# A change to a kernel

A Trainium2 kernel in Tile for eight cores. Each change is traced through the code before it is run; then its result is given, and at the end why.

## The inputs

From the reference program:

~~~python
D_MODEL = 1024
BATCH = 1
SEQ = 4096
DEPTH = 1
MEM_LEN = 256
EPS = 1e-6
LRU_WIDTH = D_MODEL
LRU_HEADS = 8
LRU_HEAD_DIM = LRU_WIDTH // LRU_HEADS
CONV_WIDTH = 4
LRU_C = 8.0
GLA_HEADS = 4
GLA_DV = D_MODEL // 8
GLA_DK = GLA_DV // 2
GLA_V_WIDTH = GLA_HEADS * GLA_DV
GLA_K_WIDTH = GLA_HEADS * GLA_DK
GLA_RANK = 16
GLA_TAU = 16.0
GLA_CHUNK = 64
XA_HEADS = 4
XA_HEAD_DIM = D_MODEL // 8
XA_WIDTH = XA_HEADS * XA_HEAD_DIM
MIX_WIDTH = LRU_WIDTH + GLA_V_WIDTH + XA_WIDTH
IN_SIZES = (LRU_WIDTH, GLA_K_WIDTH, GLA_K_WIDTH, GLA_V_WIDTH, GLA_RANK, XA_WIDTH, MIX_WIDTH)
IN_WIDTH = LRU_WIDTH + 2 * GLA_K_WIDTH + GLA_V_WIDTH + GLA_RANK + XA_WIDTH + MIX_WIDTH
kernel_name = "hybrid_rglru_gla_memxattn_parallel_heads"
_first_inputs = setup_float32
_narrow_inputs = setup_float32
~~~

The reference program's inputs, by name, type and shape, before any split over the cores:

~~~text
x: bfloat16 [1, 4096, 1024]
mem: bfloat16 [1, 256, 1024]
norm_g: bfloat16 [1, 1024]
mem_norm_g: bfloat16 [1, 1024]
w_in: bfloat16 [1, 1024, 4624]
conv_w: bfloat16 [1, 4, 1024]
conv_b: bfloat16 [1, 1024]
lru_w_a: bfloat16 [1, 8, 128, 128]
lru_b_a: bfloat16 [1, 8, 128]
lru_w_i: bfloat16 [1, 8, 128, 128]
lru_b_i: bfloat16 [1, 8, 128]
lru_lambda: bfloat16 [1, 1024]
gla_w_g2: bfloat16 [1, 16, 256]
gla_b_g: bfloat16 [1, 256]
gla_norm_g: bfloat16 [1, 512]
w_mem_kv: bfloat16 [1, 1024, 1024]
w_out: bfloat16 [1, 2048, 1024]
final_norm_g: bfloat16 [1024]
~~~

## The kernel

This version passes the check below. Parts that the changes do not touch are left out, as marked.

~~~python
import contextlib
import numpy as np
import concourse.bass as bass
from concourse import mybir
from concourse.libnrt import PhysicalAddress, get_dma_mask_from_physical, logical_to_physical_core_id
ACT = mybir.ActivationFunctionType
ALU = mybir.AluOpType
AX = mybir.AxisListType
F32 = mybir.dt.float32
F32R = mybir.dt.float32r
BF16 = mybir.dt.bfloat16
F16 = mybir.dt.float16
U8 = mybir.dt.uint8
ALL = ("core_a", "core_b", "hbm")
GROUPS = [list(range(8))]
T = 512
NB = 4
EPS = 1e-6
def input_shard_spec():
    return {"x": (None, ALL, None), "w_mem_kv": (None, None, ALL)}
def _tables():
    import ml_dtypes
    ident = np.eye(128, dtype=np.float32)
    j = np.arange(128)[:, None]
    i = np.arange(128)[None, :]
    cm = np.tile((j <= i).astype(np.uint8)[:, None, :], (1, 4, 1)).reshape(128, 512)
    sm = np.ones((128, 512), np.float32)
    sm[:, ::128] = 0.0
    rk = np.zeros((8, 128, 88), np.float32)
    for p in range(8):
        rk[p, :, p] = 1.0
        if p > 0:
            rk[p, :, 8 + p - 1] = 1.0
        rk[p, :, 16:24] = (np.arange(8) < p)
        for r in range(8):
            for r2 in range(8):
                rk[p, :, 24 + r * 8 + r2] = 1.0 if r < r2 < p else 0.0
    return ident.astype(ml_dtypes.bfloat16), ident.astype(np.float16), cm, sm, rk
def kernel(tc, ins, outs):
    nc = tc.nc
    es = contextlib.ExitStack()
    with es:
        E = mybir.EngineType
        es.enter_context(tc.manual_schedule(engines={E.PE, E.Activation, E.DVE}))
        _body(tc, nc, es, ins, outs[0])
def _to_rank0(tc, cc, sems, dst, src, entry):
    for arm in tc.SwitchCoreId([mybir.EngineType.Pool], n=128):
        rank = arm.logical % 8
# ... lines 49 to 55 left out
        else:
            if entry:
                cc.wait_entry_barrier(synchronizes=[])
            inc = sum(bin(get_dma_mask_from_physical(g, group[0])).count("1") for g in group[1:])
            for n, sem in enumerate(sems):
                cc.wait_inc(sem, inc, acquire=[dst(n)[:, 1:8]])
def _body(tc, nc, es, ins, out):
    ident_d, identh_d, cm_d, sm_d, rk_d = [nc.inline_tensor(a, name=f"tab{i}") for i, a in enumerate(_tables())]
    cst = es.enter_context(tc.sbuf_pool(name="cst", bufs=1))
    ps = es.enter_context(tc.psum_pool(name="ps", bufs=1))
    wpool = es.enter_context(tc.sbuf_pool(name="wp", bufs=5))
    wk = es.enter_context(tc.sbuf_pool(name="wk", bufs=2))
    lru_cm = tc.sbuf_pool(name="lru", bufs=1)
    lru = lru_cm.__enter__()
    early_cm = tc.sbuf_pool(name="early", bufs=1)
    early = early_cm.__enter__()
    def pt(shape, dt, tag, name):
        return ps.tile(shape, dt, tag=tag, bufs=4, name=name)
    xs = wpool.tile([128, NB, 1024], BF16, tag="w", name="xs")
    xv = ins["x"][0].rearrange("(b p) d -> p b d", p=128)
    win = ins["w_in"][0].rearrange("(k p) n -> p k n", p=128)
    wu = [wpool.tile([128, 8, 512], BF16, tag="w", name="w0")]
    for piece in ("x0", "w0", "x1", "w1", "w2", "w3", "x2", "x3"):
        i = int(piece[1])
        if piece[0] == "x":
            nc.sync.dma_start(out=xs[:, i, :], in_=xv[:, i, :])
        else:
            nc.sync.dma_start(out=wu[0][:, 2 * i:2 * i + 2, :], in_=win[:, 2 * i:2 * i + 2, 0:512])
    eps_t = cst.tile([128, 1], F32, name="eps_t")
    nc.vector.memset(eps_t[:], EPS)
    warm = cst.tile([128, 1], F32, name="warm")
    nc.scalar.activation(warm[:], eps_t[:], ACT.Sqrt)
    ngr = cst.tile([8, 128], BF16, name="ngr")
    nc.scalar.dma_start(out=ngr[:], in_=ins["norm_g"][:].rearrange("o (k p) -> (o k) p", p=128))
    identh = cst.tile([128, 128], F16, name="identh")
    nc.scalar.dma_start(out=identh[:], in_=identh_d[:])
    ident = cst.tile([128, 128], BF16, name="ident")
    nc.scalar.dma_start(out=ident[:], in_=ident_d[:])
    wg2 = cst.tile([128, 256], BF16, name="wg2")
    nc.vector.memset(wg2[:], 0.0)
    def load_w(c0, n, parts=1):
        t = wpool.tile([128, 8, n], BF16, tag="w", name=f"w{c0}")
        s = n // parts
        for i in range(parts):
            nc.sync.dma_start(out=t[:, :, i * s:(i + 1) * s], in_=win[:, :, c0 + i * s:c0 + (i + 1) * s])
        return t
    memx = wpool.tile([128, 2, 1024], BF16, tag="w", name="memx")
    nc.sync.dma_start(out=memx[:], in_=ins["mem"][0].rearrange("(b p) d -> p b d", p=128))
    for i in range(4):
        nc.sync.dma_start(out=wg2[32 * i:32 * i + 16, :], in_=ins["gla_w_g2"][0])
    wu.append(load_w(512, 512))
    wa = cst.tile([128, 8, 128], BF16, name="wa")
    wi = cst.tile([128, 8, 128], BF16, name="wi")
    nc.sync.dma_start(out=wa[:], in_=ins["lru_w_a"][0].rearrange("h i j -> i h j"))
    nc.sync.dma_start(out=wi[:], in_=ins["lru_w_i"][0].rearrange("h i j -> i h j"))
    wkv = cst.tile([128, 8, 128], BF16, name="wkv")
    nc.sync.dma_start(out=wkv[:], in_=ins["w_mem_kv"][0].rearrange("(k p) n -> p k n", p=128))
    wgl = cst.tile([128, 8, 32], BF16, name="wgl")
    nc.gpsimd.memset(wgl[:], 0.0)
    prow = [cst.tile([48, 128], BF16, name=f"prow{i}") for i in range(2)]
    PO = {}
    r0 = 0
    def prm(name, ap, n):
        nonlocal r0
        nc.gpsimd.dma_start(out=prow[r0 // 48][r0 % 48:r0 % 48 + n, :], in_=ap)
        PO[name] = r0
        r0 += n
    prm("mg", ins["mem_norm_g"][:].rearrange("o (k p) -> (o k) p", p=128), 8)
    prm("cb", ins["conv_b"][:].rearrange("o (k p) -> (o k) p", p=128), 8)
    prm("cw", ins["conv_w"][0].rearrange("w (k p) -> (w k) p", p=128), 32)
    nc.gpsimd.dma_start(out=wgl[:, :, 0:16], in_=win[:, :, 2048:2064])
    prm("ba", ins["lru_b_a"][0], 8)
    prm("bi", ins["lru_b_i"][0], 8)
    prm("lam", ins["lru_lambda"][:].rearrange("o (k p) -> (o k) p", p=128), 8)
    prm("bg", ins["gla_b_g"][:].rearrange("o (k p) -> (o k) p", p=128), 2)
    prm("gn", ins["gla_norm_g"][:].rearrange("o (k p) -> (o k) p", p=128), 4)
    ka = cst.tile([128, 8, T], BF16, tag="ka", name="ka")
    kdz, att = ka[:, 0:4, :], ka[:, 4:8, :]
    nc.gpsimd.memset(kdz, 0.0)
    nc.gpsimd.memset(att, 0.0)
    sm = cst.tile([128, 512], F32, name="sm")
    nc.gpsimd.dma_start(out=sm[:], in_=sm_d[:])
    pid = nc.gpsimd.partition_id()
    rk = cst.tile([128, 88], F32, name="rk")
    nc.gpsimd.dma_start(out=rk[:], in_=rk_d[bass.ds(pid, 1), :, :].rearrange("o p f -> (o p) f"))
    cm = cst.tile([128, 512], U8, name="cm")
    nc.sync.dma_start(out=cm[:], in_=cm_d[:])
    wqk = load_w(1024, 512)
    wv = load_w(1536, 512)
    wgx = load_w(2064, 512)
    fng = cst.tile([128, 1024], BF16, name="fng")
    nc.sync.dma_start(out=fng[:], in_=ins["final_norm_g"][:].partition_broadcast(128))
    fnr = cst.tile([8, 128], BF16, name="fnr")
    nc.sync.dma_start(out=fnr[:], in_=ins["final_norm_g"][:].rearrange("(k p) -> k p", p=128))
    ones = cst.tile([128, 1], BF16, name="ones")
    nc.vector.memset(ones[:], 1.0)
    mhalf = cst.tile([128, 16], F32, name="mhalf")
    nc.vector.memset(mhalf[:], -0.5)
    sz = cst.tile([128, 4, 2, 128], BF16, name="sz")
    gam = cst.tile([128, 8], F32, name="gam")
    def rstd_of(ss, n):
        rs = wk.tile([128, 1], F32, tag="rs", bufs=4, name="rs")
        nc.scalar.activation(rs[:], ss, ACT.Sqrt, bias=eps_t[:], scale=1.0 / n)
        return rs
    def sumsq(src):
        junk = early.tile([128, 1024], BF16, tag="junk", bufs=1, name="junk")
        ss = wk.tile([128, 1], F32, tag="ss", bufs=4, name="ss")
        nc.scalar.activation(junk[:], src, ACT.Square, accum_out=ss[:])
        return rstd_of(ss[:], 1024)
    def scaled(src, rs):
        rr = wk.tile([128, 1], F32, tag="rr", bufs=8, name="rr")
        nc.vector.reciprocal(rr[:], rs[:])
        h = early.tile([128, 1024], F16, tag="h", bufs=2, name="h")
        nc.vector.tensor_scalar(h[:], src, rr[:], None, ALU.mult)
        return h
    def h_T(h):
        tp = pt([128, 8, 128], F16, "aux", "tp")
        for k in range(8):
            nc.tensor.transpose(tp[:, k, :], h[:, k * 128:(k + 1) * 128], identh[:])
        return tp
    def g_evac(tp, g, dst):
        g = g.unsqueeze(2).to_broadcast([128, 8, 128])
        nc.vector.tensor_tensor(dst, tp[:], g, ALU.mult)
    hT = cst.tile([128, 8, T], F16, tag="hT", name="hT")
    mT = early.tile([128, 8, 256], F16, name="mT")
    glr = cst.tile([128, T], BF16, name="glr")
    pu = [pt([128, T], F32, "mm", "pu") for _ in range(4)]
    def x_diag(rs):
        dg = early.tile([128, 128], F16, tag="dg", bufs=2, name="dg")
        rr = wk.tile([128, 1], F32, tag="rr", bufs=8, name="rr")
        nc.vector.reciprocal(rr[:], rs[:])
        nc.vector.tensor_scalar(dg[:], identh[:], rr[:], None, ALU.mult)
        return dg
    def x_T(b, dg):
        for hf in range(2):
            tp = pt([128, 4, 128], F32, "aux", "tp")
            for k in range(4):
                nc.tensor.matmul(tp[:, k, :], lhsT=xs[:, b, (4 * hf + k) * 128:(4 * hf + k + 1) * 128], rhs=dg[:], start=True, stop=True)
            tps[b, hf] = tp
    def x_evac(b, hfs=(0, 1)):
        for hf in hfs:
            g = gam[:, 4 * hf:4 * hf + 4].unsqueeze(2).to_broadcast([128, 4, 128])
            nc.vector.tensor_tensor(hT[:, 4 * hf:4 * hf + 4, b * 128:(b + 1) * 128], tps[b, hf][:], g, ALU.mult)
    def u_q(b, *ms, ks=range(8)):
        sl = slice(128 * b, 128 * b + 128)
        for m in ms:
            for k in ks:
                nc.tensor.matmul(pu[m][:, sl], lhsT=wu[0][:, k, m * 128:(m + 1) * 128], rhs=hT[:, k, sl],
                                 start=(k == 0), stop=(k == 7))
    par = cst.tile([128, 48], F32, name="par")
    srcs = [(xs[:, b, :], gam[:], hT[:, :, b * 128:(b + 1) * 128]) for b in range(NB)]
    srcs += [(memx[:, b, :], par[:, 0:8], mT[:, :, b * 128:(b + 1) * 128]) for b in range(2)]
    tps = {}
    wz = cst.tile([128, T], BF16, name="wz")
    nc.vector.memset(wz[:], 0.0)
    def warm_pe(n):
        for _ in range(n):
            nc.tensor.matmul(pu[3][:], lhsT=wz[:, 0:128], rhs=wz[:], start=True, stop=True)
    par2 = cst.tile([128, 30], F32, name="par2")
    def params(i, dst):
        n = dst.shape[1]
        pp = pt([128, n], F32, "aux", "pp")
        nc.tensor.matmul(pp[:], lhsT=prow[i][0:n, :], rhs=identh[0:n, 0:n], start=True, stop=True)
        nc.vector.tensor_copy(dst[:], pp[:])
    warm_pe(8)
    pn = pt([128, 8], F32, "aux", "pn")
    nc.tensor.matmul(pn[:], lhsT=ngr[:], rhs=identh[0:8, 0:8], start=True, stop=True)
    junkv = early.tile([128, 512], BF16, name="junkv")
    ssA = wk.tile([128, 1], F32, tag="ss", bufs=4, name="ssA")
    ssB = wk.tile([128, 1], F32, tag="ssB", bufs=1, name="ssB")
    junk0 = early.tile([128, 1024], BF16, tag="junk", bufs=1, name="junk")
    nc.scalar.activation(junk0[:, 0:512], xs[:, 0, 0:512], ACT.Square, accum_out=ssA[:])
    nc.vector.tensor_tensor_reduce(junkv[:], xs[:, 0, 512:1024], xs[:, 0, 512:1024], 1.0 / 1024, EPS, ALU.mult, ALU.add, ssB[:])
    rs0 = wk.tile([128, 1], F32, tag="rs", bufs=4, name="rs")
    nc.scalar.activation(rs0[:], ssA[:], ACT.Sqrt, bias=ssB[:], scale=1.0 / 1024)
    rrs = [rs0] + [sumsq(srcs[b][0]) for b in range(1, NB)]
    dg0 = x_diag(rs0)
    x_T(0, dg0)
    nc.vector.tensor_copy(gam[:], pn[:])
    x_evac(0)
    warm_pe(2)
    u4 = (0, 1, 2, 3)
    u_q(0, *u4, ks=range(0, 4))
    x_T(1, x_diag(rrs[1]))
    x_evac(1)
    u_q(0, *u4, ks=range(4, 6))
    u_q(0, *u4, ks=range(6, 8))
    u_q(1, *u4, ks=range(0, 6))
    x_T(2, x_diag(rrs[2]))
    x_evac(2)
    u_q(1, *u4, ks=range(6, 8))
    u_q(2, *u4, ks=range(0, 4))
    x_T(3, x_diag(rrs[3]))
    x_evac(3)
    u_q(2, *u4, ks=range(4, 8))
    params(0, par)
    for b in (4, 5):
        tps[b] = scaled(srcs[b][0], sumsq(srcs[b][0]))
    def col(name, k=0, n=1):
        i = PO[name] + k
        return par[:, i:i + n] if i < 48 else par2[:, i - 48:i - 48 + n]
    def proj(w, off, n=128, mid=None):
        p = pt([n, T], F32, "mm", "pmm")
        for k in range(8):
            if k == 6 and mid:
                mid()
            nc.tensor.matmul(p[:], lhsT=w[:, k, off:off + n], rhs=hT[:, k, :], start=(k == 0), stop=(k == 7))
        return p
    uT = lru.tile([128, 8, 3 + T], BF16, name="uT")
    mlt = uT[:, :, 3:]
    uc = lru.tile([128, 8, T], BF16, tag="uc", name="uc")
    aa = lru.tile([128, 8, T], F32, name="aa")
    bx = lru.tile([128, 8, T], BF16, name="bx")
    sumr = cst.tile([128, 8], F32, name="sumr")
    hs = cst.tile([128, 24], BF16, name="hs")
    tcv = {}
    def uevac(m, p):
        nc.scalar.copy(uT[:, m, 3:], p[:])
        nc.gpsimd.tensor_copy(hs[:, 3 * m:3 * m + 3], uT[:, m, T:T + 3])
        w0 = PO["cw"] + m
        t = lru.tile([128, T], BF16, tag="tcv", bufs=4, name="tcv")
        nc.gpsimd.tensor_scalar(t[:, 3:], uT[:, m, 3:T], par[:, w0:w0 + 1], col("cb", m), ALU.mult, ALU.add)
        tcv[m] = t
    def conv(*ms, kks=(1, 2, 3)):
        for kk in kks:
            for m in ms:
                w0 = PO["cw"] + m
                dst = uc[:, m, 3:] if kk == 3 else tcv[m][:, 3:]
                nc.vector.scalar_tensor_tensor(dst, uT[:, m, 3 + kk:kk + T], par[:, w0 + 8 * kk:w0 + 8 * kk + 1], tcv[m][:, 3:], ALU.mult, ALU.add)
    def gates(m):
        pr = pt([128, T], F32, "aux", "pr")
        nc.tensor.matmul(pr[:, 3:], lhsT=wa[:, m, :], rhs=uc[:, m, 3:], start=True, stop=True)
        pi = pt([128, T], F32, "aux", "pi")
        nc.tensor.matmul(pi[:, 3:], lhsT=wi[:, m, :], rhs=uc[:, m, 3:], start=True, stop=True)
        return pr, pi
    def tanhs(m, g):
        nc.scalar.activation(aa[:, m, 3:], g[0][:, 3:], ACT.Tanh, bias=hb[:, m:m + 1], scale=0.5, accum_out=sumr[:, m:m + 1])
        nc.scalar.activation(bx[:, m, 3:], g[1][:, 3:], ACT.Tanh, bias=hb[:, 8 + m:9 + m], scale=0.5)
    def bx0(m):
        nc.vector.scalar_tensor_tensor(bx[:, m, 3:], bx[:, m, 3:], 1.0, uc[:, m, 3:], ALU.add, ALU.mult)
    def exps(m):
        a2 = lru.tile([128, T], F32, tag="a2", bufs=2, name="a2")
        nc.scalar.activation(aa[:, m, 3:], aa[:, m, 3:], ACT.Exp, bias=cc1[:, m:m + 1], scale=cc1[:, m:m + 1])
        nc.gpsimd.tensor_tensor(a2[:, 3:], aa[:, m, 3:], aa[:, m, 3:], ALU.mult)
        nc.gpsimd.tensor_scalar(mlt[:, m, 3:], a2[:, 3:], -0.25, 0.25, ALU.mult, ALU.add)
    spl = lru.tile([128, 2, T], F32, tag="spl", name="spl")
    for m in range(4):
        u_q(3, m)
        uevac(m, pu[m])
    pg = pt([128, T], F32, "aux", "pg")
    for k in range(8):
        r = 32 * (k % 4)
        nc.tensor.matmul(pg[r:r + 32, :], lhsT=wgl[:, k, :], rhs=hT[:, k, :], start=(k < 4), stop=(k >= 4), tile_position=(0, r))
    nc.scalar.copy(glr[:], pg[:])
    conv(0, kks=(1,))
    params(1, par2)
    hb = cst.tile([128, 16], F32, name="hb")
    nc.vector.tensor_scalar(hb[:], col("ba", 0, 16), 0.5, None, ALU.mult)
    nbg = cst.tile([128, 2], F32, name="nbg")
    nc.vector.tensor_scalar(nbg[:], col("bg", 0, 2), -1.0, None, ALU.mult)
    conv(0, kks=(2, 3))
    conv(1)
    splam = cst.tile([128, 8], F32, name="splam")
    nc.scalar.activation(splam[:], col("lam", 0, 8), ACT.Softplus, scale=-1.0)
    cc1 = cst.tile([128, 8], F32, name="cc1")
    ccT = cst.tile([128, 8], F32, name="ccT")
    cum = cst.tile([128, 2, T], F32, name="cum")
    kva = cst.tile([128, 8, 256], F32R, tag="kva", name="kva")
    kvs = cst.tile([128, 256], F32R, name="kvs")
    G = {}
    def decays():
        for t in range(2):
            pl = pt([128, T], F32, "aux", "pl")
            nc.tensor.matmul(pl[:], lhsT=wg2[:, t * 128:(t + 1) * 128], rhs=glr[:], start=True, stop=True)
            nc.scalar.activation(spl[:, t, :], pl[:], ACT.Softplus, bias=nbg[:, t:t + 1], scale=-1.0)
    for m in range(4, 8):
        p = proj(wu[1], (m - 4) * 128, mid=decays if m == 4 else None)
        if m == 4:
            uevac(m, p)
            nc.scalar.activation(warm[:], eps_t[:], ACT.Tanh)
            conv(2, 3)
            nc.vector.tensor_scalar(cc1[:], splam[:], -4.0, None, ALU.mult)
            nc.vector.tensor_scalar(ccT[:], splam[:], -4.0 * T, None, ALU.mult)
            G[0] = gates(0)
            hts = [h_T(tps[b]) for b in (4, 5)]
            for b in (4, 5):
                g_evac(hts[b - 4], *srcs[b][1:])
            tanhs(0, G[0])
            continue
        uevac(m, p)
        if m == 7:
            kvp = pt([128, 256], F32, "aux", "kvp")
            for k in range(8):
                nc.tensor.matmul(kvp[:], lhsT=wkv[:, k, :], rhs=mT[:, k, :], start=(k == 0), stop=(k == 7))
            nc.scalar.copy(kvs[:], kvp[:])
        G[m - 4] = gates(m - 4)
        tanhs(m - 4, G[m - 4])
        if m % 2:
            conv(m - 1, m)
    exps(0)
    hr = cst.tile([128, 8, 24], BF16, name="hr")
    with tc.collective(replica_groups=GROUPS, shared_outs=[hr[:]], sems=1) as cc:
        inc = cc.remote_dma_broadcast_einops(hr[:], hs[:], remote_sem=cc.sems[0], repeat="R p f -> S p R f")
        cc.wait_inc(cc.sems[0], inc, acquire=[hr[:]])
    with tc.collective(replica_groups=GROUPS, shared_outs=[kva[:]], sems=1) as cc:
        inc = cc.remote_dma_broadcast_einops(kva[:], kvs[:], remote_sem=cc.sems[0], repeat="R p f -> S p R f")
        cc.wait_inc(cc.sems[0], inc, acquire=[kva[:]])
    for t in range(2):
        nc.vector.tensor_tensor_scan(cum[:, t, :], sm[:], spl[:, t, :], 0.0, ALU.mult, ALU.add)
    qs = lru.tile([128, 2, T], BF16, tag="qs", name="qs")
    ks = lru.tile([128, 2, T], BF16, tag="ks", name="ks")
    vs = cst.tile([128, 4, 512], BF16, name="vs")
    c4 = cum[:].rearrange("p t (c i) -> p t c i", i=128)
    dm = spl
    sdec = cst.tile([128, 3, 2, 4], F32, name="sdec")
    dml = wk.tile([128, 2, 4], F32, tag="dml", bufs=1, name="dml")
    eq = lru.tile([128, 2, T], BF16, tag="eq", name="eq")
    ek = lru.tile([128, 2, T], BF16, tag="ek", name="ek")
    ld = cst.tile([128, 2], F32, name="ld")
    qd = cst.tile([128, 2, T], BF16, name="qd")
    for i in range(4):
        p = proj(wqk, 128 * i)
        G[4 + i] = gates(4 + i)
        if i < 2:
            nc.vector.tensor_scalar(qs[:, i, :], p[:], 0.125, None, ALU.mult)
        else:
            nc.vector.tensor_copy(ks[:, i - 2, :], p[:])
        tanhs(4 + i, G[4 + i])
        exps(i + 1)
        if i == 0:
            nc.vector.tensor_tensor(dml[:], c4[:, :, :, 63], c4[:, :, :, 127], ALU.subtract)
            nc.vector.tensor_reduce(ld[:], c4[:, :, :, 127], AX.X, ALU.add)
            for t in range(2):
                nc.vector.tensor_tensor(dm[:, t, :].rearrange("p (c i) -> p c i", i=128), c4[:, t],
                                        c4[:, t, :, 63:64].to_broadcast([128, 4, 128]), ALU.subtract)
        if i == 1:
            nc.scalar.activation(sdec[:, 0], c4[:, :, :, 63], ACT.Exp, scale=-1.0 / 16)
            nc.scalar.activation(sdec[:, 1], dml[:], ACT.Exp, scale=1.0 / 16)
            nc.scalar.activation(sdec[:, 2], c4[:, :, :, 127], ACT.Exp, scale=-1.0 / 16)
        if i == 2:
            nc.scalar.activation(ek[:], dm[:], ACT.Exp, scale=1.0 / 16)
            nc.scalar.activation(eq[:], dm[:], ACT.Exp, scale=-1.0 / 16)
    def pv_tile(c):
        p = pt([128, T], F32, "mm", "pv")
        for k in range(8):
            nc.tensor.matmul(p[:], lhsT=hT[:, k, c * 128:(c + 1) * 128], rhs=wv[:, k, :], start=(k == 0), stop=(k == 7))
        nc.scalar.copy(vs[:, c, :], p[:])
    for t in range(2):
        for hh in range(2):
            sl = slice(64 * hh, 64 * hh + 64)
            nc.vector.tensor_tensor(kdz[sl, 2 * t + hh, :], ks[sl, t, :], ek[sl, t, :], ALU.mult)
    for t in range(2):
        nc.vector.tensor_tensor(qd[:, t, :], qs[:, t, :], eq[:, t, :], ALU.mult)
    pv_tile(0)
    exps(5)
    hsel = wk.tile([128, 24, 8], F32, tag="hsel", bufs=1, name="hsel")
    nc.vector.tensor_tensor(hsel[:], hr[:].rearrange("p r f -> p f r"),
                            rk[:, 8:16].unsqueeze(1).to_broadcast([128, 24, 8]), ALU.mult)
    halo = wk.tile([128, 24], F32, tag="halo", bufs=1, name="halo")
    nc.vector.tensor_reduce(halo[:], hsel[:], AX.X, ALU.add)
    nc.vector.tensor_copy(uT[:, :, 0:3], halo[:].rearrange("p (m c) -> p m c", c=3))
    ct = wk.tile([128, 2, 8, 3], F32, tag="ct", bufs=1, name="ct")
    def wcol(name, k=0, n=8):
        return col(name, k, n).unsqueeze(2).to_broadcast([128, n, 3])
    for kk in range(4):
        nc.vector.tensor_tensor(ct[:, 1], uT[:, :, kk:kk + 3], wcol("cw", 8 * kk), ALU.mult)
        nc.vector.tensor_tensor(ct[:, 0] if kk < 3 else uc[:, :, 0:3], ct[:, 1], wcol("cb") if kk == 0 else ct[:, 0], ALU.add)
    pv_tile(1)
    exps(6)
    pv_tile(2)
    exps(7)
    ph = pt([128, 2, 8, 3], F32, "aux", "ph")
    for m in range(8):
        nc.tensor.matmul(ph[:, 0, m, :], lhsT=wa[:, m, :], rhs=uc[:, m, 0:3], start=True, stop=True)
# ... lines 430 to 435 left out
    qx = cst.tile([128, 4, T], F32R, tag="qx", name="qx")
    def qx_tile(h):
        p = proj(wgx, h * 128)
        nc.scalar.copy(qx[:, h, :], p[:])
    krT = cst.tile([128, 2, 4, 128], BF16, name="krT")
# ... lines 441 to 450 left out
    ae = cst.tile([128, 8, 2], F32, name="ae")
    sr3 = wk.tile([128, 8], F32, tag="sr3", bufs=1, name="sr3")
    nc.vector.tensor_reduce(sr3[:], ct[:, 0], AX.X, ALU.add)
    nc.vector.tensor_tensor(sumr[:], sumr[:], sr3[:], ALU.add)
    apre = wk.tile([128, 8], F32, tag="apre", bufs=1, name="apre")
# ... lines 456 to 478 left out
    kv = cst.tile([128, 4, 2, 128], BF16, name="kv")
    st = cst.tile([128, 2, 128], F32, name="st")
    gs = cst.tile([128, 130], F32, name="gs")
    gr = cst.tile([128, 8, 130], F32, name="gr")
    ar = cst.tile([128, 9, 16], F32, name="ar")
    nc.gpsimd.memset(ar[:, 0, :], 0.0)
    def sqrt_m(m):
        nc.scalar.activation(mlt[:, m, 3:], mlt[:, m, 3:], ACT.Sqrt)
    def lscan(m):
        nc.vector.tensor_tensor(bx[:, m, :], bx[:, m, :], mlt[:, m, :], ALU.mult)
        hj = lru.tile([128, T], F32, tag="a2", bufs=2, name="hj")
        nc.vector.tensor_tensor_scan(hj[:], aa[:, m, :], bx[:, m, :], 0.0, ALU.mult, ALU.add)
        return hj
    def lscans(*ms):
        prev = None
        for m in ms:
            hj = lscan(m)
            if prev is not None:
                nc.vector.tensor_copy(ae[:, m - 1, 1:2], prev[:, T - 1:T])
            prev = hj
        nc.vector.tensor_copy(ae[:, m, 1:2], prev[:, T - 1:T])
    def chunk_kv(c):
        pk = pt([128, 2, 128], F32, "aux", "pk")
        for t in range(2):
            for hh in range(2):
                sl = slice(64 * hh, 64 * hh + 64)
                nc.tensor.matmul(pk[sl, t, :], lhsT=krT[:, t, c, sl], rhs=vs[:, c, (2 * t + hh) * 128:(2 * t + hh + 1) * 128],
                                 start=True, stop=True, tile_position=(0, 64 * hh))
        for t in range(2):
            nc.scalar.activation(kv[:, c, t, :], pk[:, t, :], ACT.Copy, scale=sdec[:, 1, t, c:c + 1])
    sqrt_m(0)
    nc.scalar.activation(mlt[:, :, 0:3], mlt[:, :, 0:3], ACT.Sqrt)
    sqrt_m(1)
    chunk_kv(0)
# ... lines 513 to 518 left out
    qx_tile(2)
    sqrt_m(4)
    sqrt_m(5)
    qx_tile(3)
    sqrt_m(6)
    sqrt_m(7)
    vb = lru.tile([128, 4, 256], BF16, tag="qs", name="vb")
    nc.gpsimd.tensor_copy(vb[:], kva[:, 4:8, :])
    lscans(0, 1, 2, 3)
    for c in range(1, 4):
        for t in range(2):
            nc.vector.scalar_tensor_tensor(st[:, t, :], kv[:, 0, t, :] if c == 1 else st[:, t, :], sdec[:, 2, t, c:c + 1], kv[:, c, t, :], ALU.mult, ALU.add)
    nc.vector.tensor_copy(gs[:, 0:128].bitcast(BF16), st[:].rearrange("p t v -> p (t v)"))
    nc.vector.tensor_copy(gs[:, 128:130], ld[:])
    with tc.collective(replica_groups=GROUPS, shared_outs=[gr[:]], sems=1) as cc:
        inc = cc.remote_dma_broadcast_einops(gr[:], gs[:], remote_sem=cc.sems[0], repeat="R p f -> S p R f")
        cc.wait_inc(cc.sems[0], inc, acquire=[gr[:]])
    vmm = cst.tile([128, 2, 4, 128], BF16, name="vmm")
    pvt = pt([128, 2, 4, 128], BF16, "aux", "pvt")
    for h in range(4):
        for mb in range(2):
            nc.tensor.transpose(pvt[:, mb, h, :], vb[:, h, mb * 128:(mb + 1) * 128], ident[:])
    nc.scalar.copy(vmm[:], pvt[:])
    sg = cst.tile([128, 16, T], BF16, name="sg")
    wg = {i: load_w(2576 + 512 * i, 512) for i in (2, 3, 0, 1)}
    def gproj(m):
        return proj(wg[m // 4], (m % 4) * 128)
    def silu(m, p):
        nc.scalar.activation(sg[:, m, :], p[:], ACT.Silu)
    for m in (8, 9, 10, 11):
        silu(m, gproj(m))
    lscans(4, 5, 6)
    ldr = wk.tile([128, 2, 8], F32, tag="ldr", bufs=1, name="ldr")
    nc.vector.tensor_copy(ldr[:].rearrange("p t r -> p r t"), gr[:, :, 128:130])
    wl = wk.tile([128, 2, 8, 8], F32, tag="wl", bufs=1, name="wl")
    for t in range(2):
        nc.vector.tensor_tensor(wl[:, t], rk[:, 24:88].rearrange("p (r s) -> p r s", s=8),
                                ldr[:, t, :].unsqueeze(1).to_broadcast([128, 8, 8]), ALU.mult)
    wr = wk.tile([128, 2, 8], F32, tag="wr", bufs=1, name="wr")
    nc.vector.tensor_reduce(wr[:], wl[:], AX.X, ALU.add)
    nc.scalar.activation(wr[:], wr[:], ACT.Exp, scale=-1.0 / 16)
    lscans(7)
    with tc.collective(replica_groups=GROUPS, shared_outs=[ar[:, 1:9, :]], sems=1) as cc:
        inc = cc.remote_dma_broadcast_einops(ar[:, 1:9, :], ae[:].rearrange("p m e -> p (m e)"), remote_sem=cc.sems[0], repeat="R p f -> S p R f")
        cc.wait_inc(cc.sems[0], inc, acquire=[ar[:, 1:9, :]])
    sc = 128 ** -0.5
    pes = []
    def xa_scores(b):
        pe4 = late.tile([128, 4, 256], BF16, tag="pe", bufs=2, name="pe4") if b else lru.tile([128, 4, 256], BF16, tag="eq", name="pe4")
        nm = wk.tile([128, 4], F32, tag="nm", bufs=2, name="nm")
        nmx = wk.tile([128, 4], F32, tag="nmx", bufs=2, name="nmx")
        sums = wk.tile([128, 4], F32, tag="sums", bufs=2, name="sums")
        rsm = wk.tile([128, 4], F32, tag="rsm", bufs=2, name="rsm")
        pscrs = []
        for hp in range(2):
            pscr = pt([128, 2, 256], F32, "aux", "pscr")
            for i in range(2):
                nc.tensor.matmul(pscr[:, i, :], lhsT=qx[:, 2 * hp + i, b * 128:(b + 1) * 128], rhs=kva[:, 2 * hp + i, :], start=True, stop=True)
            nc.vector.tensor_reduce(nm[:, 2 * hp:2 * hp + 2], pscr[:], AX.X, ALU.max)
            nc.vector.tensor_scalar(nmx[:, 2 * hp:2 * hp + 2], nm[:, 2 * hp:2 * hp + 2], -sc, None, ALU.mult)
            pscrs.append(pscr)
        for h in range(4):
            nc.scalar.activation(pe4[:, h, :], pscrs[h // 2][:, h % 2, :], ACT.Exp, bias=nmx[:, h:h + 1], scale=sc, accum_out=sums[:, h:h + 1])
        yield
        for hp in range(2):
            nc.vector.reciprocal(rsm[:, 2 * hp:2 * hp + 2], sums[:, 2 * hp:2 * hp + 2])
            for h in (2 * hp, 2 * hp + 1):
                nc.vector.tensor_scalar(pe4[:, h, :], pe4[:, h, :], rsm[:, h:h + 1], None, ALU.mult)
        pes.append(pe4)
    def xa_T(b):
        ptT = pt([128, 4, 2, 128], BF16, "aux", "ptT")
        for h in range(4):
            for mb in range(2):
                nc.tensor.transpose(ptT[:, h, mb, :], pes[b][:, h, mb * 128:(mb + 1) * 128], ident[:])
        pT = late.tile([128, 4, 2, 128], BF16, tag="pT", bufs=2, name="pT") if b else lru.tile([128, 4, 2, 128], BF16, tag="ek", name="pT")
        nc.scalar.copy(pT[:], ptT[:])
        return pT
    def xa_pv(b, pT):
        pxo = pt([128, 4, 128], F32, "aux", "pxo")
        for h in range(4):
            for mb in range(2):
                nc.tensor.matmul(pxo[:, h, :], lhsT=vmm[:, mb, h, :], rhs=pT[:, h, mb, :], start=(mb == 0), stop=(mb == 1))
        bs = slice(b * 128, b * 128 + 128)
        nc.vector.tensor_tensor(sg[:, 12:16, bs], pxo[:], sg[:, 12:16, bs], ALU.mult)
    xa0 = xa_scores(0)
    next(xa0)
    nc.vector.tensor_tensor(wr[:], wr[:], rk[:, 16:24].unsqueeze(1).to_broadcast([128, 2, 8]), ALU.mult)
    s_c = lru.tile([128, 4, 2, 128], F32, tag="spl", name="s_c")
    for r in range(7):
# ... lines 608 to 623 left out
    sA = wk.tile([128, 8, 8], F32, tag="sA", bufs=1, name="sA")
    sE = wk.tile([128, 8, 8], F32, tag="sE", bufs=1, name="sE")
    nc.vector.tensor_copy(sA[:], arv[:, :, :, 0])
    nc.vector.tensor_copy(sE[:], arv[:, :, :, 1])
    sH = wk.tile([128, 8, 8], F32, tag="sH", bufs=1, name="sH")
# ... lines 629 to 631 left out
    h0 = cst.tile([128, 8], F32, name="h0")
    nc.vector.tensor_reduce(h0[:], sH[:], AX.X, ALU.add)
    def rescan(m):
        hh_ = lru.tile([128, T], BF16, tag="hh", bufs=2, name="hh_")
        nc.vector.tensor_tensor_scan(hh_[:], aa[:, m, :], bx[:, m, :], h0[:, m:m + 1], ALU.mult, ALU.add)
        nc.gpsimd.tensor_tensor(sg[:, m, :], hh_[:], sg[:, m, :], ALU.mult)
    osb = lru.tile([128, 4, T], BF16, tag="spl", name="osb")
    osq = lru.tile([128, 8, T], BF16, tag="uc", name="osq")
# ... lines 640 to 654 left out
    def pss_mm(h):
        for c in range(4):
            nc.tensor.matmul(pss[:, h, c:c + 1], lhsT=osq[:, h, c * 128:(c + 1) * 128], rhs=ones[:], start=True, stop=True)
    def gla_norm(h):
        pb = pt([128, T], F32, "aux", "pb")
        for c in range(4):
            nc.tensor.matmul(pb[:, c * 128:(c + 1) * 128], lhsT=rsb[:, 4 * h + c:4 * h + c + 1].to_broadcast([128, 128]), rhs=ident[:], start=True, stop=True)
        nc.vector.tensor_tensor(sg[:, 8 + h, :], osb[:, h], pb[:], ALU.mult)
# ... lines 663 to 675 left out
    ms = wk.tile([128, 16], F32, tag="ms", bufs=1, name="ms")
    nc.vector.tensor_scalar(ms[:], pss[:].rearrange("p h c -> p (h c)"), EPS, None, ALU.add)
    rst = wk.tile([128, 16], F32, tag="rst", bufs=1, name="rst")
    nc.gpsimd.tensor_tensor(rst[:], ms[:], mhalf[:], ALU.pow)
    rsb = wk.tile([128, 16], BF16, tag="rsb", bufs=1, name="rsb")
# ... lines 681 to 694 left out
    for i in (2, 3, 0, 1):
        w = wpool.tile([128, 4, 1024], BF16, tag="w", name=f"wo{i}")
        nc.sync.dma_start(out=w[:], in_=wov[:, 4 * i:4 * i + 4, :])
        wo.append(w)
    KO = list(range(8, 16)) + list(range(8))
    def op_mm(p, b, ns, k0, k1):
        bs = slice(b * 128, b * 128 + 128)
        for k in range(k0, k1):
            nc.tensor.matmul(p[:], lhsT=sg[:, KO[k], bs], rhs=wo[k // 4][:, k % 4, ns], start=(k == 0), stop=(k == 15))
    lru_cm.__exit__(None, None, None)
    late = es.enter_context(tc.sbuf_pool(name="late", bufs=1, reuse_waits="tile"))
    xr = wpool.tile([128, NB, 1024], BF16, tag="w", name="xr")
    nc.sync.dma_start(out=xr[:], in_=xv)
    zb = cst.tile([128, 2, 1024], F32, tag="hT", name="zb")
    def gather(shared, sems):
        return tc.collective(replica_groups=GROUPS, shared_outs=shared, sems=sems, alternate_barrier_sems=True)
    def to_rank0(cc, sems, dst, src, outs_, entry, own=None, act=False):
        _to_rank0(tc, cc, sems, dst, src, entry)
        last = len(sems) - 1
        eng = mybir.EngineType
        for arm in tc.SwitchCoreId([eng.SP, eng.Activation] if act else [eng.SP], n=128):
            if arm.logical % 8 == 0:
                for o, i in ([own] if own else [(outs_[n][:, 0], src[n]) for n in range(len(sems))]):
                    nc.sync.dma_start(out=o, in_=i)
                for n in range(len(sems) - act):
                    nc.sync.dma_start(out=outs_[n][:, 1:8], in_=dst(n)[:, 1:8])
                if act:
                    nc.scalar.dma_start(out=outs_[last][:, 1:8], in_=dst(last)[:, 1:8])
    HS = [slice(0, 512), slice(512, 1024)]
    ov = out[0].rearrange("(r b p) d -> b p r d", r=8, p=128)
    es2 = contextlib.ExitStack()
    for b in range(NB - 1):
        z = zb[:, b % 2]
        zf = late.tile([128, 1024], F32, tag="zf", bufs=2, name="zf")
        zo = late.tile([128, 1024], BF16, tag="zo", bufs=2, name="zo")
        rec = late.tile([128, 8, 1024], BF16, tag="rec", bufs=2, name="rec")
        sz2 = wk.tile([128, 2], F32, tag="sz2", bufs=2, name="sz2")
        ssz = wk.tile([128, 1], F32, tag="ssz", bufs=2, name="ssz")
        rr = wk.tile([128, 1], F32, tag="rr", bufs=8, name="rr")
        for n, ns in enumerate(HS):
# ... lines 735 to 749 left out
            jk = late.tile([128, 512], BF16, tag="jk", bufs=2, name="jk")
# ... lines 751 to 758 left out
            if n == 0 and b == NB - 2:
                sse = wk.tile([128, 1], F32, tag="sse", bufs=1, name="sse")
# ... lines 761 to 766 left out
        else:
            rq = wk.tile([128, 1], F32, tag="rq", bufs=1, name="rq")
# ... lines 769 to 776 left out
        else:
            cs = [slice(256 * i, 256 * i + 256) for i in (0, 2, 1, 3)]
            rec3 = [cst.tile([128, 8, 512], BF16, tag=t, name="rec3") for t in ("kva", "qx", "ka")]
# ... lines 780 to 783 left out
    HT = (76, 52)
    TO = (384, 460)
    JS = ((0, 3), (3, 8))
# ... lines 787 to 790 left out
    fnc = cst.tile([128, 8], F32, name="fnc")
    nc.vector.tensor_copy(fnc[:], pf[:])
    for i in range(2):
        zq[i] = late.tile([128, 8, HT[i]], BF16, tag=f"zq{i}", name="zq")
        zt[i] = late.tile([128, 8, HT[i]], BF16, tag=f"zt{i}", name="zt")
    def part_z(i, n):
        return pt([128, n, HT[i]], F32, "mm", "pzt")
    def part_mm(i, js, pz, j0):
        for j in js:
            p = pz[:, j - j0, :]
            ds = slice(j * 128, j * 128 + 128)
            nc.tensor.matmul(p, lhsT=xr[:, 3, ds], rhs=ident[:, TO[i] - 384:TO[i] - 384 + HT[i]], start=True, stop=False)
            for k in range(16):
                nc.tensor.matmul(p, lhsT=wo[k // 4][:, k % 4, ds], rhs=sg[:, KO[k], TO[i]:TO[i] + HT[i]], start=False, stop=(k == 15))
    def part_el(i, j0, j1, pz):
        n = j1 - j0
        nc.scalar.activation(zq[i][:, j0:j1], pz[:], ACT.Square, scale=1.0 / 32)
        nc.vector.tensor_tensor(zt[i][:, j0:j1], pz[:], fnc[:, j0:j1].unsqueeze(2).to_broadcast([128, n, HT[i]]), ALU.mult)
    def part_tp(i, q):
        return pt([HT[i], JS[q][1] - JS[q][0], 128], BF16, "aux", "ztp")
    def part_T(i, q, tp, js):
        for j in js:
            nc.tensor.transpose(tp[:, j - JS[q][0], :], zt[i][:, j, :], ident[:])
    def part_sq(i, pq, js):
        for j in js:
            nc.tensor.matmul(pq[:], lhsT=zq[i][:, j, :], rhs=ones[:], start=(j == 0), stop=(j == 7))
    def part_rr(i, pq):
        rs = wk.tile([HT[i], 1], F32, tag=f"rs3{i}", bufs=1, name="rs3")
        nc.scalar.activation(rs[:], pq[:], ACT.Sqrt, bias=eps_t[0:HT[i]])
        rr = wk.tile([HT[i], 1], F32, tag=f"rr3{i}", bufs=1, name="rr3")
        nc.vector.reciprocal(rr[:], rs[:])
        return rr
    def part_out(i, tps, rr):
        n_, to = HT[i], TO[i]
        zo = late.tile([n_, 1024], BF16, tag=f"zo3{i}", name="zo3")
        cs = [slice(128 * a, 128 * b) for a, b in JS]
        nc.scalar.activation(zo[:, cs[0]], tps[0][:].rearrange("p j d -> p (j d)"), ACT.Copy, scale=rr[:])
        nc.vector.tensor_scalar(zo[:, cs[1]], tps[1][:].rearrange("p j d -> p (j d)"), rr[:], None, ALU.mult)
        dst = (lambda n: rec3[n][0:n_]) if i == 0 else (lambda n: rec3[2][n_ * n:n_ * n + n_])
        to_rank0(cc, cc.sems[4 + 2 * i:6 + 2 * i], dst, [zo[:, c] for c in HS], [ov2[to:to + n_, :, c] for c in HS], False,
                 own=(ov2[to:to + n_, 0, :], zo[:]), act=(i == 1))
# ... lines 832 to 863 left out
~~~

## The check

Each version is built for the chip and then run in the instruction-level simulator with its race detector on. The run must end, and the outputs must be finite and agree with the reference within bounds. A version can fail by a data race, a semaphore race, a deadlock, NaN or inf, wrong values, a read of memory that it has not written, or a refusal by the build. The simulator fills memory that was never written with NaN and refuses most reads of bytes that still belong to an earlier tile. Tile gives a tile its slot at its first write; tiles of one tag take their slots in the order in which the code first writes them, while other ready work may be reordered; a deadlock over slots is found when the kernel is built. The race detector takes semaphore waits and drains, with what follows from them, as order. Queue order serves between TensorE's matmuls and transposes, except in the row-tile case below; on another engine it does not order a compute instruction's write after an earlier compute instruction's read, whatever the distance. It also counts as data races, when nothing orders them, two engines on one PSUM bank and 32-partition quadrant, reads included; two matmuls from different row tiles of one tiling mode into one bank and quadrant; and two Pool instructions in which different Q7 cores both read or both write the same 16 partitions, the cores being counted from each operand's start partition. A wait on an engine's compute instruction covers its earlier compute instructions. Most reads of SBUF or PSUM bytes last written under another tensor's name are refused, padding included.

## Change 1, to the kernel above

~~~diff
--- before.py
+++ after.py
@@ -17,7 +17,7 @@
 NB = 4
 EPS = 1e-6
 def input_shard_spec():
-    return {"x": (None, ALL, None), "w_mem_kv": (None, None, ALL)}
+    return {"x": (None, ALL, None), "mem": (None, ALL, None)}
 def _tables():
     import ml_dtypes
     ident = np.eye(128, dtype=np.float32)
@@ -99,8 +99,8 @@
         for i in range(parts):
             nc.sync.dma_start(out=t[:, :, i * s:(i + 1) * s], in_=win[:, :, c0 + i * s:c0 + (i + 1) * s])
         return t
-    memx = wpool.tile([128, 2, 1024], BF16, tag="w", name="memx")
-    nc.sync.dma_start(out=memx[:], in_=ins["mem"][0].rearrange("(b p) d -> p b d", p=128))
+    memx = wpool.tile([32, 1024], BF16, tag="w", name="memx")
+    nc.sync.dma_start(out=memx[:], in_=ins["mem"][0])
     for i in range(4):
         nc.sync.dma_start(out=wg2[32 * i:32 * i + 16, :], in_=ins["gla_w_g2"][0])
     wu.append(load_w(512, 512))
@@ -108,8 +108,7 @@
     wi = cst.tile([128, 8, 128], BF16, name="wi")
     nc.sync.dma_start(out=wa[:], in_=ins["lru_w_a"][0].rearrange("h i j -> i h j"))
     nc.sync.dma_start(out=wi[:], in_=ins["lru_w_i"][0].rearrange("h i j -> i h j"))
-    wkv = cst.tile([128, 8, 128], BF16, name="wkv")
-    nc.sync.dma_start(out=wkv[:], in_=ins["w_mem_kv"][0].rearrange("(k p) n -> p k n", p=128))
+    wkv = cst.tile([128, 8, 1024], BF16, tag="sg", name="wkv")
     wgl = cst.tile([128, 8, 32], BF16, name="wgl")
     nc.gpsimd.memset(wgl[:], 0.0)
     prow = [cst.tile([48, 128], BF16, name=f"prow{i}") for i in range(2)]
@@ -141,6 +140,9 @@
     cm = cst.tile([128, 512], U8, name="cm")
     nc.sync.dma_start(out=cm[:], in_=cm_d[:])
     wqk = load_w(1024, 512)
+    wkd = ins["w_mem_kv"][0].rearrange("(k p) n -> p k n", p=128)
+    for i in range(2):
+        nc.sync.dma_start(out=wkv[:, :, 512 * i:512 * i + 512], in_=wkd[:, :, 512 * i:512 * i + 512])
     wv = load_w(1536, 512)
     wgx = load_w(2064, 512)
     fng = cst.tile([128, 1024], BF16, name="fng")
@@ -162,22 +164,8 @@
         ss = wk.tile([128, 1], F32, tag="ss", bufs=4, name="ss")
         nc.scalar.activation(junk[:], src, ACT.Square, accum_out=ss[:])
         return rstd_of(ss[:], 1024)
-    def scaled(src, rs):
-        rr = wk.tile([128, 1], F32, tag="rr", bufs=8, name="rr")
-        nc.vector.reciprocal(rr[:], rs[:])
-        h = early.tile([128, 1024], F16, tag="h", bufs=2, name="h")
-        nc.vector.tensor_scalar(h[:], src, rr[:], None, ALU.mult)
-        return h
-    def h_T(h):
-        tp = pt([128, 8, 128], F16, "aux", "tp")
-        for k in range(8):
-            nc.tensor.transpose(tp[:, k, :], h[:, k * 128:(k + 1) * 128], identh[:])
-        return tp
-    def g_evac(tp, g, dst):
-        g = g.unsqueeze(2).to_broadcast([128, 8, 128])
-        nc.vector.tensor_tensor(dst, tp[:], g, ALU.mult)
     hT = cst.tile([128, 8, T], F16, tag="hT", name="hT")
-    mT = early.tile([128, 8, 256], F16, name="mT")
+    mT = early.tile([128, 8, 32], F16, name="mT")
     glr = cst.tile([128, T], BF16, name="glr")
     pu = [pt([128, T], F32, "mm", "pu") for _ in range(4)]
     def x_diag(rs):
@@ -203,8 +191,6 @@
                 nc.tensor.matmul(pu[m][:, sl], lhsT=wu[0][:, k, m * 128:(m + 1) * 128], rhs=hT[:, k, sl],
                                  start=(k == 0), stop=(k == 7))
     par = cst.tile([128, 48], F32, name="par")
-    srcs = [(xs[:, b, :], gam[:], hT[:, :, b * 128:(b + 1) * 128]) for b in range(NB)]
-    srcs += [(memx[:, b, :], par[:, 0:8], mT[:, :, b * 128:(b + 1) * 128]) for b in range(2)]
     tps = {}
     wz = cst.tile([128, T], BF16, name="wz")
     nc.vector.memset(wz[:], 0.0)
@@ -228,7 +214,7 @@
     nc.vector.tensor_tensor_reduce(junkv[:], xs[:, 0, 512:1024], xs[:, 0, 512:1024], 1.0 / 1024, EPS, ALU.mult, ALU.add, ssB[:])
     rs0 = wk.tile([128, 1], F32, tag="rs", bufs=4, name="rs")
     nc.scalar.activation(rs0[:], ssA[:], ACT.Sqrt, bias=ssB[:], scale=1.0 / 1024)
-    rrs = [rs0] + [sumsq(srcs[b][0]) for b in range(1, NB)]
+    rrs = [rs0] + [sumsq(xs[:, b, :]) for b in range(1, NB)]
     dg0 = x_diag(rs0)
     x_T(0, dg0)
     nc.vector.tensor_copy(gam[:], pn[:])
@@ -249,8 +235,19 @@
     x_evac(3)
     u_q(2, *u4, ks=range(4, 8))
     params(0, par)
-    for b in (4, 5):
-        tps[b] = scaled(srcs[b][0], sumsq(srcs[b][0]))
+    ssm = wk.tile([32, 1], F32, tag="ssm", bufs=1, name="ssm")
+    junkm = early.tile([128, 1024], BF16, tag="junk", bufs=1, name="junkm")
+    nc.scalar.activation(junkm[0:32, :], memx[:], ACT.Square, accum_out=ssm[:])
+    rsm_ = wk.tile([32, 1], F32, tag="rsm_", bufs=1, name="rsm_")
+    nc.scalar.activation(rsm_[:], ssm[:], ACT.Sqrt, bias=eps_t[0:32], scale=1.0 / 1024)
+    rrm = wk.tile([32, 1], F32, tag="rrm", bufs=1, name="rrm")
+    nc.vector.reciprocal(rrm[:], rsm_[:])
+    hm = early.tile([32, 1024], F16, name="hm")
+    nc.vector.tensor_scalar(hm[:], memx[:], rrm[:], None, ALU.mult)
+    i32 = wk.tile([128, 32], F32, tag="i32", bufs=1, name="i32")
+    nc.vector.tensor_reduce(i32[:], ident[:].rearrange("p (g q) -> p q g", q=32), AX.X, ALU.add)
+    i4 = early.tile([128, 128], F32R, name="i4")
+    nc.vector.tensor_copy(i4[:].rearrange("p (g q) -> p g q", q=32), i32[:].unsqueeze(1).to_broadcast([128, 4, 32]))
     def col(name, k=0, n=1):
         i = PO[name] + k
         return par[:, i:i + n] if i < 48 else par2[:, i - 48:i - 48 + n]
@@ -320,8 +317,24 @@
     cc1 = cst.tile([128, 8], F32, name="cc1")
     ccT = cst.tile([128, 8], F32, name="ccT")
     cum = cst.tile([128, 2, T], F32, name="cum")
-    kva = cst.tile([128, 8, 256], F32R, tag="kva", name="kva")
-    kvs = cst.tile([128, 256], F32R, name="kvs")
+    kva = cst.tile([128, 8, 384], F32R, tag="kva", name="kva")
+    kvs = cst.tile([128, 384], F32R, name="kvs")
+    kvh = cst.tile([128, 2, 512], F32R, tag="vs", name="kvh")
+    def mem_kv():
+        for n in range(2):
+            pkv = pt([128, 512], F32, "aux", "pkv")
+            for k in range(8):
+                r = 32 * (k % 4)
+                nc.tensor.matmul(pkv[r:r + 32, :], lhsT=mT[:, k, :], rhs=wkv[:, k, 512 * n:512 * n + 512], start=(k < 4), stop=(k >= 4), tile_position=(0, r))
+            nc.vector.tensor_copy(kvh[:, n, :], pkv[:])
+    def mem_sum():
+        pk2 = pt([128, 4, 32], F32, "aux", "pk2")
+        for h in range(4):
+            nc.tensor.matmul(pk2[:, h, :], lhsT=kvh[:, 0, h * 128:(h + 1) * 128], rhs=i4[:, 0:32], start=True, stop=True)
+        pv2 = pt([128, 512], F32, "aux", "pv2")
+        nc.tensor.matmul(pv2[:], lhsT=i4[:], rhs=kvh[:, 1, :], start=True, stop=True)
+        nc.scalar.copy(kvs[:, 0:128], pk2[:].rearrange("p h m -> p (h m)"))
+        nc.scalar.copy(kvs[:, 128:384].bitcast(BF16), pv2[:])
     G = {}
     def decays():
         for t in range(2):
@@ -337,17 +350,13 @@
             nc.vector.tensor_scalar(cc1[:], splam[:], -4.0, None, ALU.mult)
             nc.vector.tensor_scalar(ccT[:], splam[:], -4.0 * T, None, ALU.mult)
             G[0] = gates(0)
-            hts = [h_T(tps[b]) for b in (4, 5)]
-            for b in (4, 5):
-                g_evac(hts[b - 4], *srcs[b][1:])
+            tpm = pt([128, 8, 32], F16, "aux", "tpm")
+            for k in range(8):
+                nc.tensor.transpose(tpm[:, k, :], hm[:, k * 128:(k + 1) * 128], identh[0:32, 0:32])
+            nc.vector.tensor_tensor(mT[:], tpm[:], par[:, 0:8].unsqueeze(2).to_broadcast([128, 8, 32]), ALU.mult)
             tanhs(0, G[0])
             continue
         uevac(m, p)
-        if m == 7:
-            kvp = pt([128, 256], F32, "aux", "kvp")
-            for k in range(8):
-                nc.tensor.matmul(kvp[:], lhsT=wkv[:, k, :], rhs=mT[:, k, :], start=(k == 0), stop=(k == 7))
-            nc.scalar.copy(kvs[:], kvp[:])
         G[m - 4] = gates(m - 4)
         tanhs(m - 4, G[m - 4])
         if m % 2:
@@ -357,14 +366,10 @@
     with tc.collective(replica_groups=GROUPS, shared_outs=[hr[:]], sems=1) as cc:
         inc = cc.remote_dma_broadcast_einops(hr[:], hs[:], remote_sem=cc.sems[0], repeat="R p f -> S p R f")
         cc.wait_inc(cc.sems[0], inc, acquire=[hr[:]])
-    with tc.collective(replica_groups=GROUPS, shared_outs=[kva[:]], sems=1) as cc:
-        inc = cc.remote_dma_broadcast_einops(kva[:], kvs[:], remote_sem=cc.sems[0], repeat="R p f -> S p R f")
-        cc.wait_inc(cc.sems[0], inc, acquire=[kva[:]])
     for t in range(2):
         nc.vector.tensor_tensor_scan(cum[:, t, :], sm[:], spl[:, t, :], 0.0, ALU.mult, ALU.add)
     qs = lru.tile([128, 2, T], BF16, tag="qs", name="qs")
     ks = lru.tile([128, 2, T], BF16, tag="ks", name="ks")
-    vs = cst.tile([128, 4, 512], BF16, name="vs")
     c4 = cum[:].rearrange("p t (c i) -> p t c i", i=128)
     dm = spl
     sdec = cst.tile([128, 3, 2, 4], F32, name="sdec")
@@ -382,6 +387,10 @@
             nc.vector.tensor_copy(ks[:, i - 2, :], p[:])
         tanhs(4 + i, G[4 + i])
         exps(i + 1)
+        if i == 1:
+            mem_kv()
+        if i == 3:
+            mem_sum()
         if i == 0:
             nc.vector.tensor_tensor(dml[:], c4[:, :, :, 63], c4[:, :, :, 127], ALU.subtract)
             nc.vector.tensor_reduce(ld[:], c4[:, :, :, 127], AX.X, ALU.add)
@@ -395,6 +404,10 @@
         if i == 2:
             nc.scalar.activation(ek[:], dm[:], ACT.Exp, scale=1.0 / 16)
             nc.scalar.activation(eq[:], dm[:], ACT.Exp, scale=-1.0 / 16)
+    with tc.collective(replica_groups=GROUPS, shared_outs=[kva[:]], sems=1) as cc:
+        inc = cc.remote_dma_broadcast_einops(kva[:], kvs[:], remote_sem=cc.sems[0], repeat="R p f -> S p R f")
+        cc.wait_inc(cc.sems[0], inc, acquire=[kva[:]])
+    vs = cst.tile([128, 4, 512], BF16, tag="vs", name="vs")
     def pv_tile(c):
         p = pt([128, T], F32, "mm", "pv")
         for k in range(8):
@@ -522,8 +535,11 @@
     qx_tile(3)
     sqrt_m(6)
     sqrt_m(7)
-    vb = lru.tile([128, 4, 256], BF16, tag="qs", name="vb")
-    nc.gpsimd.tensor_copy(vb[:], kva[:, 4:8, :])
+    vmm = cst.tile([128, 2, 4, 128], BF16, name="vmm")
+    vga = kva[:, :, 128:384].bitcast(BF16).rearrange("p (m g) f -> p m g f", g=4)
+    for g in range(4):
+        gl = slice(32 * g, 32 * g + 32)
+        nc.gpsimd.tensor_copy(vmm[gl].rearrange("p m h d -> p m (h d)"), vga[gl, :, g, :])
     lscans(0, 1, 2, 3)
     for c in range(1, 4):
         for t in range(2):
@@ -533,13 +549,7 @@
     with tc.collective(replica_groups=GROUPS, shared_outs=[gr[:]], sems=1) as cc:
         inc = cc.remote_dma_broadcast_einops(gr[:], gs[:], remote_sem=cc.sems[0], repeat="R p f -> S p R f")
         cc.wait_inc(cc.sems[0], inc, acquire=[gr[:]])
-    vmm = cst.tile([128, 2, 4, 128], BF16, name="vmm")
-    pvt = pt([128, 2, 4, 128], BF16, "aux", "pvt")
-    for h in range(4):
-        for mb in range(2):
-            nc.tensor.transpose(pvt[:, mb, h, :], vb[:, h, mb * 128:(mb + 1) * 128], ident[:])
-    nc.scalar.copy(vmm[:], pvt[:])
-    sg = cst.tile([128, 16, T], BF16, name="sg")
+    sg = cst.tile([128, 16, T], BF16, tag="sg", name="sg")
     wg = {i: load_w(2576 + 512 * i, 512) for i in (2, 3, 0, 1)}
     def gproj(m):
         return proj(wg[m // 4], (m % 4) * 128)
@@ -573,7 +583,7 @@
         for hp in range(2):
             pscr = pt([128, 2, 256], F32, "aux", "pscr")
             for i in range(2):
-                nc.tensor.matmul(pscr[:, i, :], lhsT=qx[:, 2 * hp + i, b * 128:(b + 1) * 128], rhs=kva[:, 2 * hp + i, :], start=True, stop=True)
+                nc.tensor.matmul(pscr[:, i, :], lhsT=qx[:, 2 * hp + i, b * 128:(b + 1) * 128], rhs=kva[:, :, (2 * hp + i) * 32:(2 * hp + i) * 32 + 32], start=True, stop=True)
             nc.vector.tensor_reduce(nm[:, 2 * hp:2 * hp + 2], pscr[:], AX.X, ALU.max)
             nc.vector.tensor_scalar(nmx[:, 2 * hp:2 * hp + 2], nm[:, 2 * hp:2 * hp + 2], -sc, None, ALU.mult)
             pscrs.append(pscr)
~~~

### Trace

1. The diff in order.
 - Spec: `mem` is now split eight ways on its rows, and `w_mem_kv` is whole.
 - `memx` becomes [32,1024] (wp tag "w"). `wkv` becomes [128,8,1024] under cst tag "sg", loaded by two DMAs after `wqk`.
 - `scaled`, `h_T`, `g_evac` and `srcs` go. `mT` shrinks to [128,8,32].
 - New: `ssm`, `rsm_`, `rrm`, `i32` (wk); `junkm`, `hm`, `i4` (early).
 - `kva` and `kvs` rows grow to 384 F32R. `kvh` takes tag "vs".
 - `mem_kv` and `mem_sum` use aux banks. `tpm` replaces `hts`. The `kvp` block goes.
 - The `kva` collective moves behind the `wqk` loop. `vs` gets a tag.
 - `vb` and `pvt` go. Four Pool copies fill `vmm`. `sg` gets a tag.
 - The score matmul's `rhs` becomes a [128,8,32] view.

2. Shapes at the source. 256 memory rows over 8 cores give 32, so `ins["mem"][0]` is [32,1024]. `w_mem_kv` is 1024 wide: 512 columns of K, then 512 of V. `wkd` is [128,8,1024], and the two loads cover columns 0..511 and 512..1023. Every byte of `wkv` has a writer.

3. Is the norm chain legal on 32 rows? `junkm[0:32, :]`, `memx[:]`, `ssm`, `eps_t[0:32]` and `rrm` all start at partition 0 and have 32 rows. `hm` is written whole. The unwritten rows of `junkm` are never read. The "junk" slot comes from earlier sumsq calls whose output nobody reads. Closed.

4. Transposes. For k=0, `tpm[:, 0, :]` takes `hm[:, 0:128]` [32,128] against `identh[0:32, 0:32]`, giving [128,32]; k=7 ends at column 1024. The output is F16 in PSUM, 64 bytes per k. The Trainium skill's PSUM page says a 2-byte transpose writes aligned pairs; 32 elements from a multiple of 64 bytes are whole pairs. All eight use row tile 0, in one bank. `mT` is then one DVE product with a single PSUM operand, and `par[:, 0:8]` is "mg", filled by `params(0, par)`.

5. `mem_kv`, at i=1. k=0 writes rows 0..31 with start true, k=3 rows 96..127 with start true, k=4 adds to rows 0..31, and k=7 adds to rows 96..127. Could one start clear another group? The clear covers the bank times the written quadrant, and each group has its own quadrant. The row tile is 128 deep for all, and N=512 fills one bank exactly. Row 32g+q of `kvh` holds row q's sum over k=g and g+4. `mT` (written at m=4) and `i4` are in `early`; every printed line up to here leaves that pool open, and the first omission after the function header's helpers comes behind the loop.

6. `mem_sum`, at i=3. `i32[p,q]` sums `ident[p, 32g+q]` over g: 1 where p%32==q, with F32 output. `i4` repeats it four times. K: out[d,q] = sum over p of `kvh[p, 0, h*128+d]` times that mask, adding the four partial rows. V: `i4` as lhsT gives out[c,n] = V[c%32, n], replicated in all four quadrants; 512 columns, one bank. The four K matmuls share a bank, each with start and stop; nothing accumulates over them, so a later clear loses no data. Both operands are F32R and were written as F32R by DVE.

7. PSUM slots. aux has 4. At i=1, `pr`, `pi`, `pkv`, `pkv` make four; `tanhs(5)` precedes `mem_kv` on ACT, and DVE empties each `pkv`. At i=3, `pk2` and `pv2` follow `tanhs(7)`, and ACT empties both. No evacuation lies behind an instruction that needs its slot. No cycle.

8. Tags. "vs": `kvh` is 2*512*4 = 4096 bytes, `vs` 4*512*2 = 4096. `vs` is first written in `pv_tile(0)`, behind `mem_sum`. "sg": `wkv` 16384, `sg` 16384; `silu` comes behind `mem_kv`. `wkv` takes no "w" slot, so xs, w0, memx, w512, wqk still fill the five, and `wkv`'s loads wait on no release.

9. Space, in bytes. cst: minus 2048 (wkv), plus 4096 (kva), plus 512 (kvs) = +2560. early: `mT` -3584, `h` to `hm` -2048, `i4` +512 = -5120. wk gains a little over 128. While `early` is open the sum falls. Printed tiles then: cst 94442, wp 40960, lru 63536, early 6656, together 205594, plus about 3 KiB of wk, below about 208 KiB. Later, printed `late` tiles come to about 63.5 KB, in place of lru's 63536 and early's 6656. Unseen tiles prevent an exact total, but nothing printed overflows.

10. Collective. `kvs[:, 0:128]` and `kvs[:, 128:384].bitcast(BF16)` (256 words, 512 BF16) cover the whole row before the send. `kva[:, R, :]` takes 384 words per rank. All Pool work needed by `mem_sum`'s predecessors (conv products, early `exps`) precedes it in the code. `rec3` under tag "kva" needs 8192 of 12288 bytes.

11. Does the trip as F32R spoil BF16 pairs? The skill's DMA page says a float32r destination casts from float32 in an ordinary DMA. If this broadcast rounded, the low BF16 of each word would suffer. The skill does not say that a remote broadcast converts; source and destination here have one dtype, so a byte copy is the natural reading. This stays a risk, without a printed line proving a failure.

12. Indices at the reader. `vga[p, m, g, f]` is rank 4m+g. For g=1, rows 32..63 of `vmm` with m=0 take rank 1, and with m=1 rank 5; because V is replicated, rows 32..63 hold V[0..31]. So memory position mb*128+32g+q is row q of rank 4mb+g. Scores run over `kva[:, :, 32h:32h+32]` as rank*32+q. The same order, so any rank numbering gives the same attention sum.

13. Pool neighbours. The four copies read and write rows 32g..32g+31, disjoint from each other, SBUF to SBUF, both operands at the same start. Cores counted from the start make core 0 serve rows 32..47 at g=1, where a 128-row Pool instruction uses core 2. Does another Pool instruction touch the same bytes? `kva` had one Pool reader, `vb`, now gone; `vmm` has no other Pool writer in print. No shared bytes, though a detector that ignored bytes would object where nothing orders the two.

14. The score matmul: `rhs` [128,8,32] has 256 columns, the size of `pscr[:, i, :]`. Inner runs are 32 words, with a row step of 384. The element count agrees; whether the builder wants equal ranks is not shown. `vmm` on PE waits for the Pool copies in place of the removed ACT copy; the `wr` chain and `pes` are untouched.

15. Left out, among others: parts of `_to_rank0` and the GLA output; the verdict does not lean on them. No printed fault was found. The riskiest new access is the BF16 V read through `vga` out of the F32R `kva`; it is closed by `cc.wait_inc(cc.sems[0], inc, acquire=[kva[:]])` for order and by the bitcast write of `kvs[:, 128:384]` for content. Remaining doubts are the F32R transport, the 3-D moving operand and the Pool core rule. The forecast is a pass.

Verdict before the run: it passes the check (chance of passing: 70 in 100).

### Result

The version passed the check.

## Why change 1 passed

A near version deadlocked:

~~~text
concourse.bass_interp.DeadlockException: Deadlock detected!
Tile junk_220 (needed by I-222, InstActivation from kernel.py::165) is waiting for a slot of tag 'junk' (without tag= or offset=, a tile's tag is its name) of pool 'early' (bufs=1); all of that tag's slots are held by junk_215.
Tile w1536_177 (needed by I-178, InstDMACopy from kernel.py::100) is waiting for a slot of tag 'w' of pool 'wp' (bufs=5); all of that tag's slots are held by memx_136, w0_115, w1024_173, w512_142, xs_114.
If the tiles on a line above must be live at the same time, raise bufs= for their tag or give some of them another tag.
[cut]
~~~

From that version to this one:

~~~diff
--- before.py
+++ after.py
@@ -237,5 +237,6 @@
     params(0, par)
     ssm = wk.tile([32, 1], F32, tag="ssm", bufs=1, name="ssm")
-    nc.scalar.activation(junk0[0:32, :], memx[:], ACT.Square, accum_out=ssm[:])
+    junkm = early.tile([128, 1024], BF16, tag="junk", bufs=1, name="junkm")
+    nc.scalar.activation(junkm[0:32, :], memx[:], ACT.Square, accum_out=ssm[:])
     rsm_ = wk.tile([32, 1], F32, tag="rsm_", bufs=1, name="rsm_")
     nc.scalar.activation(rsm_[:], ssm[:], ACT.Sqrt, bias=eps_t[0:32], scale=1.0 / 1024)
~~~

The easiest place to break was the scratch output of the new sum of squares. Tag "junk" of pool early has `bufs=1`, and `sumsq` makes a fresh "junk" tile for each of blocks 1 to 3 after `junk0`. The line that keeps the order is `junkm = early.tile([128, 1024], BF16, tag="junk", bufs=1, name="junkm")`: the memory's Square writes a tile of its own, so `junk0` has its last access before the `sumsq` calls and its slot is freed for them.

The near version wrote `junk0[0:32, :]` in that place, after those calls. `junk0` then had to stay live until an activation that stands later on ACT, while an earlier activation needed its slot. The message says this: junk_220, needed by I-222, waits for a slot held by junk_215, which is `junk0`: a `sumsq` tile has no access after its own Square. The w1536_177 line is likely a consequence: its five holders include `xs` and `memx`, whose readers sit behind the stuck activation.

The rule, from the message and the stated slot rule: a tile keeps its slot until its last access, and tiles of one tag are first written in code order.

For the other risks, the `kvs` writes, the rank order in `vga` and in the scores, and the quadrant groups of `mem_kv` hold as traced.

The trace in hindsight. The forecast was right. Step 3 came nearest to the deciding place: it noted that the "junk" slot comes from earlier `sumsq` calls, but closed on unread output, not on the fresh tile that lets `junk0` go.





Step 9's total covers printed tiles only, as it says. The pass settles, in the simulator, step 11's transport of BF16 pairs, step 13's core rule and step 14's 3-D `rhs`; on a chip none of these was run.

To carry over. When a change adds a late write to a scratch tile whose tag has one slot, check whether other tiles of that tag are first written in between; if so, and the engine's order is fixed as here by `manual_schedule`, give the late write a new tile of the tag, raise `bufs=` for the tag or give one of the tiles another tag.
